# Gated delta-rule chunk loop: key–key and key–query products fused into one matmul per head over both PSUM banks, with double-buffered query weights

A Trainium2 kernel in raw Bass, reviewed for correctness before it was run.

## The reference

~~~python
import jax, jax.numpy as jnp
from jax import lax
import numpy as np
D_MODEL = 1024
BATCH = 1
SEQ = 1024
DEPTH = 1
ATTN_HEAD_DIM = 64
ATTN_HEADS_PER_GROUP = 4
ATTN_GROUPS = ((128, 1), (512, 4), (2048, 16))
N_ATTN_GROUPS = 3
ATTN_HEADS = ATTN_HEADS_PER_GROUP * N_ATTN_GROUPS
ATTN_WIDTH = ATTN_HEADS * ATTN_HEAD_DIM
ATTN_OUT_WIDTH = ATTN_HEADS_PER_GROUP * ATTN_HEAD_DIM
ATTN_BLOCK = 128
DN_HEADS = 4
DN_HEAD_DIM = 128
DN_WIDTH = DN_HEADS * DN_HEAD_DIM
DN_CONV = 4
DN_CHUNK = 64
D_FF = 2816
FFN_CONV = 3
NORM_EPS = 1e-6
IN_SIZES = (ATTN_WIDTH, ATTN_WIDTH, ATTN_WIDTH,
            3 * DN_WIDTH,
            DN_HEADS, DN_HEADS,
            DN_WIDTH,
            D_MODEL, D_MODEL)
IN_WIDTH = sum(IN_SIZES)
kernel_name = "hybrid_dilated_attn_gated_deltanet_convglu"
def rms_norm(x, w):
    x32 = x.astype(jnp.float32)
    y = x32 * lax.rsqrt(jnp.mean(x32 * x32, axis=-1, keepdims=True) + NORM_EPS)
    return (y * w.astype(jnp.float32)).astype(x.dtype)
def l2_norm(x):
    return x * lax.rsqrt(jnp.sum(x * x, axis=-1, keepdims=True) + NORM_EPS)
def causal_dwconv(x, w):
    K = w.shape[0]
    S = x.shape[1]
    xp = jnp.pad(x, ((0, 0), (K - 1, 0), (0, 0)))
    return sum(xp[:, j:j + S] * w[j] for j in range(K))
def dilated_window_attention(q, k, v, window, dilation):
    B, S, H, Dh = q.shape
    span = window // dilation
    L = S // dilation
    nb = -(-L // ATTN_BLOCK)
    Lp = nb * ATTN_BLOCK
    Bp = B * dilation
    def to_blocks(t):
        t = t.astype(jnp.float32).reshape(B, L, dilation, H, Dh).transpose(0, 2, 1, 3, 4)
        t = t.reshape(Bp, L, H, Dh)
        t = jnp.pad(t, ((0, 0), (0, Lp - L), (0, 0), (0, 0)))
        return t.reshape(Bp, nb, ATTN_BLOCK, H, Dh)
    qb, kb, vb = to_blocks(q), to_blocks(k), to_blocks(v)
    def band_keys(t):
        prev = jnp.pad(t[:, :-1], ((0, 0), (1, 0), (0, 0), (0, 0), (0, 0)))
        return jnp.concatenate([prev, t], axis=2)
    kw, vw = band_keys(kb), band_keys(vb)
    s = jnp.einsum('bnqhd,bnkhd->bnhqk', qb, kw) * (Dh ** -0.5)
    blk = jnp.arange(nb)[:, None] * ATTN_BLOCK
    qpos = blk + jnp.arange(ATTN_BLOCK)[None, :]
    kpos = blk - ATTN_BLOCK + jnp.arange(2 * ATTN_BLOCK)[None, :]
    rel = qpos[:, :, None] - kpos[:, None, :]
    valid = (rel >= 0) & (rel <= span) & (kpos[:, None, :] >= 0)
    s = jnp.where(valid[None, :, None], s, -jnp.inf)
    m = jnp.max(s, axis=-1, keepdims=True)
    p = jnp.exp(s - m)
    den = jnp.sum(p, axis=-1)
    o = jnp.einsum('bnhqk,bnkhd->bnqhd', p, vw) / jnp.swapaxes(den, 2, 3)[..., None]
    lse = jnp.swapaxes(m[..., 0] + jnp.log(den), 2, 3)
    o = o.reshape(Bp, Lp, H, Dh)[:, :L].reshape(B, dilation, L, H, Dh)
    o = o.transpose(0, 2, 1, 3, 4).reshape(B, S, H, Dh)
    lse = lse.reshape(Bp, Lp, H)[:, :L].reshape(B, dilation, L, H)
    lse = lse.transpose(0, 2, 1, 3).reshape(B, S, H)
    return o, lse
def gated_delta_rule_chunked(q, k, v, g, beta):
    B, S, H, dk = q.shape
    dv = v.shape[-1]
    C = DN_CHUNK
    N = S // C
    def chunk(t):
        return t.reshape(B, N, C, H, -1).transpose(0, 3, 1, 2, 4)
    qc, kc, vc = chunk(q), chunk(k), chunk(v)
    gc = jnp.cumsum(g.reshape(B, N, C, H).transpose(0, 3, 1, 2), axis=-1)
    bc = beta.reshape(B, N, C, H).transpose(0, 3, 1, 2)[..., None]
    kb, vb = kc * bc, vc * bc
    incl = jnp.tril(jnp.ones((C, C), dtype=bool))
    strict = jnp.tril(jnp.ones((C, C), dtype=bool), -1)
    decay = jnp.exp(jnp.where(incl, gc[..., :, None] - gc[..., None, :], -jnp.inf))
    M = jnp.where(strict, jnp.einsum('bhncd,bhnjd->bhncj', kb, kc) * decay, 0.0)
    A = jnp.eye(C, dtype=jnp.float32) + M
    rhs = jnp.concatenate([vb, kb * jnp.exp(gc)[..., None]], axis=-1)
    uw = lax.linalg.triangular_solve(A, rhs, left_side=True, lower=True, unit_diagonal=True)
    u, w = uw[..., :dv], uw[..., dv:]
    qk = jnp.einsum('bhncd,bhnjd->bhncj', qc, kc) * decay
    q_dec = qc * jnp.exp(gc)[..., None]
    k_dec = kc * jnp.exp(gc[..., -1:] - gc)[..., None]
    g_last = jnp.exp(gc[..., -1])
    def step(state, inp):
        u_i, w_i, qk_i, qd_i, kd_i, gl_i = inp
        v_new = u_i - jnp.einsum('bhcd,bhde->bhce', w_i, state)
        o_i = (jnp.einsum('bhcd,bhde->bhce', qd_i, state)
               + jnp.einsum('bhcj,bhje->bhce', qk_i, v_new))
        state = state * gl_i[..., None, None] + jnp.einsum('bhcd,bhce->bhde', kd_i, v_new)
        return state, o_i
    xs = tuple(jnp.moveaxis(t, 2, 0) for t in (u, w, qk, q_dec, k_dec, g_last))
    state0 = jnp.zeros((B, H, dk, dv), dtype=jnp.float32)
    _, o = lax.scan(step, state0, xs)
    return o.transpose(1, 0, 3, 2, 4).reshape(B, S, H, dv)
def hybrid_mixer(xn, w_in, dn_conv_w, dn_a_log, dn_dt_bias, dn_onorm_w, w_pa, w_pb, w_o):
    B, S, _ = xn.shape
    proj = xn @ w_in
    split_at = [int(i) for i in np.cumsum(IN_SIZES)[:-1]]
    aq, ak, av, dqkv, dbeta, da, dz, gate_a, gate_b = jnp.split(proj, split_at, axis=-1)
    hs = (B, S, N_ATTN_GROUPS, ATTN_HEADS_PER_GROUP, ATTN_HEAD_DIM)
    aq, ak, av = aq.reshape(hs), ak.reshape(hs), av.reshape(hs)
    outs, lses = [], []
    for gi, (window, dilation) in enumerate(ATTN_GROUPS):
        o_g, lse_g = dilated_window_attention(aq[:, :, gi], ak[:, :, gi], av[:, :, gi], window, dilation)
        outs.append(o_g)
        lses.append(lse_g)
    alpha = jax.nn.softmax(jnp.stack(lses, axis=0), axis=0)
    o_a = jnp.sum(alpha[..., None] * jnp.stack(outs, axis=0), axis=0)
    o_a = o_a.reshape(B, S, ATTN_OUT_WIDTH).astype(xn.dtype)
    dqkv = jax.nn.silu(causal_dwconv(dqkv, dn_conv_w)).astype(jnp.float32)
    dq, dk, dv = jnp.split(dqkv, 3, axis=-1)
    hd = (B, S, DN_HEADS, DN_HEAD_DIM)
    dq = l2_norm(dq.reshape(hd)) * (DN_HEAD_DIM ** -0.5)
    dk = l2_norm(dk.reshape(hd))
    dv = dv.reshape(hd)
    beta = jax.nn.sigmoid(dbeta.astype(jnp.float32))
    g = -jnp.exp(dn_a_log.astype(jnp.float32)) * jax.nn.softplus(
        da.astype(jnp.float32) + dn_dt_bias.astype(jnp.float32))
    o_b = gated_delta_rule_chunked(dq, dk, dv, g, beta)
    o_b = rms_norm(o_b, dn_onorm_w) * jax.nn.silu(dz.astype(jnp.float32).reshape(hd))
    o_b = o_b.reshape(B, S, DN_WIDTH).astype(xn.dtype)
    y = jax.nn.sigmoid(gate_a) * (o_a @ w_pa) + jax.nn.sigmoid(gate_b) * (o_b @ w_pb)
    return y @ w_o
def conv_glu_ffn(xn, w_up, conv_w, conv_b, w_down):
    h = causal_dwconv(xn @ w_up, conv_w) + conv_b
    gate, val = jnp.split(h, 2, axis=-1)
    return (jax.nn.silu(gate) * val) @ w_down
def setup_inputs(seed: int = 0) -> dict:
    key = jax.random.key(seed)
    ks = jax.random.split(key, 20)
    f32 = jnp.float32
    def nrm(k, shape, scale):
        return jax.random.normal(k, shape, f32) * scale
    dt = jnp.exp(jax.random.uniform(ks[5], (DEPTH, DN_HEADS), f32)
                 * (jnp.log(0.1) - jnp.log(0.001)) + jnp.log(0.001))
    return {
        "x": nrm(ks[0], (BATCH, SEQ, D_MODEL), 1.0),
        "norm1_w": 1.0 + nrm(ks[1], (DEPTH, D_MODEL), 0.02),
        "w_in": nrm(ks[2], (DEPTH, D_MODEL, IN_WIDTH), D_MODEL ** -0.5),
        "dn_conv_w": nrm(ks[3], (DEPTH, DN_CONV, 3 * DN_WIDTH), DN_CONV ** -0.5),
        "dn_a_log": jnp.log(jax.random.uniform(ks[4], (DEPTH, DN_HEADS), f32, 1.0, 16.0)),
        "dn_dt_bias": dt + jnp.log(-jnp.expm1(-dt)),
        "dn_onorm_w": 1.0 + nrm(ks[6], (DEPTH, DN_HEAD_DIM), 0.02),
        "w_pa": nrm(ks[7], (DEPTH, ATTN_OUT_WIDTH, D_MODEL), ATTN_OUT_WIDTH ** -0.5),
        "w_pb": nrm(ks[8], (DEPTH, DN_WIDTH, D_MODEL), DN_WIDTH ** -0.5),
        "w_o": nrm(ks[9], (DEPTH, D_MODEL, D_MODEL), D_MODEL ** -0.5),
        "norm2_w": 1.0 + nrm(ks[10], (DEPTH, D_MODEL), 0.02),
        "w_up": nrm(ks[11], (DEPTH, D_MODEL, 2 * D_FF), D_MODEL ** -0.5),
        "ffn_conv_w": nrm(ks[12], (DEPTH, FFN_CONV, 2 * D_FF), FFN_CONV ** -0.5),
        "ffn_conv_b": nrm(ks[13], (DEPTH, 2 * D_FF), 0.01),
        "w_down": nrm(ks[14], (DEPTH, D_FF, D_MODEL), D_FF ** -0.5),
        "final_norm_w": 1.0 + nrm(ks[15], (D_MODEL,), 0.02),
    }
def reference(x, norm1_w, w_in, dn_conv_w, dn_a_log, dn_dt_bias, dn_onorm_w, w_pa, w_pb, w_o,
              norm2_w, w_up, ffn_conv_w, ffn_conv_b, w_down, final_norm_w):
    for l in range(DEPTH):
        h = x + hybrid_mixer(rms_norm(x, norm1_w[l]), w_in[l], dn_conv_w[l], dn_a_log[l],
                             dn_dt_bias[l], dn_onorm_w[l], w_pa[l], w_pb[l], w_o[l])
        x = h + conv_glu_ffn(rms_norm(h, norm2_w[l]), w_up[l], ffn_conv_w[l], ffn_conv_b[l], w_down[l])
    return rms_norm(x, final_norm_w)
_drawn_inputs = setup_inputs
def setup_inputs(seed=0):
    import zlib
    import numpy as np
    out = dict(_drawn_inputs(seed))
    spreads = {}
    factors = {'norm1_w': 4.433,
     'dn_onorm_w': 7.956,
     'norm2_w': 13.966,
     'ffn_conv_b': 27.247,
     'final_norm_w': 8.183}
    for name, (base, spread) in spreads.items():
        noise = np.random.default_rng([zlib.crc32(name.encode()), seed]).standard_normal(out[name].shape)
        drawn = base * np.exp(spread * noise) if base else spread * noise
        out[name] = __import__('jax').numpy.asarray(drawn.astype(out[name].dtype))
    for name, factor in factors.items():
        out[name] = (out[name] * factor).astype(out[name].dtype)
    return out
~~~

## The kernel before

This version passed the check below.

Parts that the change does not touch are left out, as marked.

~~~python
from contextlib import ExitStack
import concourse.bass as bass
from concourse import mybir
F32 = mybir.dt.float32
F32R = mybir.dt.float32r
ALU = mybir.AluOpType
ACT = mybir.ActivationFunctionType
AX = mybir.AxisListType.X
P = 128
S = 1024
D = 1024
NT = S // P
KT = D // P
HALF = 512
EPS = 1e-6
DH = 64
AH = 4
GROUPS = ((128, 1), (512, 4), (2048, 16))
NG = len(GROUPS)
AW = NG * AH * DH
AO = AH * DH
OC = DH + 2
ATT_SCALE = DH ** -0.5
NEG = -1.0e30
NH = 4
DK = 128
DW = NH * DK
CONV = 4
BASE = 16
NBLK = P // BASE
LEVELS = (4, 5, 6)
NBR = (AO + DW) // P
FF = 2816
FT = FF // P
FCONV = 3
COL_Q, COL_K, COL_V = 0, AW, 2 * AW
COL_DN = 3 * AW
COL_BA = COL_DN + 3 * DW
COL_Z = COL_BA + 2 * NH
COL_GATE = COL_Z + DW
OL_AT, OH_AT, PRAW_AT, LAST_ROW_AT = 158880, 183456, 208288, 224672
PT_FFN = 0
PT_BIAS = FCONV * 2 * FT
PT_DN = PT_BIAS + 2 * FT
PT_N2 = PT_DN + CONV * 3 * NH
PT_COLS = PT_N2 + KT
# ... lines 47 to 72 left out
OFF_PE = ("nv", "load", "ml", "sv0", "sv1", "sv2", "ts", "tl", "ex")
def att_units():
    return [(g, i) for g in range(NG) for i in range(NT)]
FIRST_DIRECT = NT - 1
def mixer_schedule(jobs):
# ... lines 78 to 83 left out
    GAP = {"a_qk": 3, "a_pT": 2, "a_pv": 1}
# ... lines 85 to 147 left out
def build(nc, x, norm1_w, w_in, dn_conv_w, dn_a_log, dn_dt_bias, dn_onorm_w, w_pa, w_pb, w_o,
# ... lines 149 to 152 left out
    conv_d = nc.dram_tensor("conv_d", [4 * NH, P, S], F32, kind="Internal").ap()
    og_d = nc.dram_tensor("og_d", [NG, S, AH * OC], F32, kind="Internal").ap()
    ob_d = nc.dram_tensor("ob_d", [NH, P, S], F32, kind="Internal").ap()
    gate_d = nc.dram_tensor("gate_d", [2 * KT, P, S], F32, kind="Internal").ap()
    h_d = nc.dram_tensor("h_d", [S, D], F32, kind="Internal").ap()
    glu_d = nc.dram_tensor("glu_d", [FT, P, S], F32, kind="Internal").ap()
    gsum_d = nc.dram_tensor("gsum_d", [FT, P, HALF], F32, kind="Internal").ap()
    rows_d = nc.dram_tensor("rows_d", [2, NT, NH * P], F32, kind="Internal").ap()
    m_d = nc.dram_tensor("m_d", [NT, NBLK, NH, BASE, BASE], F32, kind="Internal").ap()
    t_d = nc.dram_tensor("t_d", [NT, NBLK, NH, 2, BASE, BASE], F32, kind="Internal").ap()
    with ExitStack() as top:
        top.enter_context(nc.allow_non_contiguous_dma(reason="a few small parameter rows"))
        def sem(name):
            return top.enter_context(nc.semaphore(name))
        def psum(name, cols=HALF):
            return top.enter_context(nc.psum_tensor(name, [P, cols], F32))
        def sb(ctx, name, shape, dt=F32):
            return ctx.enter_context(nc.sbuf_tensor(name, shape, dt))
# ... lines 171 to 198 left out
class UpRoom:
    def __init__(self, nc, sem, xh, xh_at, xl, xl_at, ring, s_raw, base):
        KB = 1024
        half = KT // 2
        def at(name, shape, offset, dt=F32):
            return nc.alloc_sbuf_tensor_at(name, shape, dt, offset=offset)
        self.t_at = base
# ... lines 206 to 290 left out
def load_branch_columns(eng, raw, m, w_pa2, w_pb2, loaded):
    cols = slice(m * P, (m + 1) * P)
    load_columns(eng, raw[:, 0:AO // P, :], w_pa2[:, cols], loaded)
    load_columns(eng, raw[:, AO // P:NBR, :], w_pb2[:, cols], loaded)
def norm_head(nc, sem, xd, norm1_w, norm2_w, dn_conv_w, ffn_conv_w, ffn_conv_b, ident, ones, prm, small,
              xs, xn, junk, n1w, stage, tps, prm_ps, acc, xh, xl, w_in2, ring, m_ring, s_x):
    ss, ms, rstd, mhalf = small[:, 0:8], small[:, 8:16], small[:, 16:24], small[:, 24:32]
# ... lines 298 to 354 left out
    def constants(pool):
        nc.gpsimd.memset(mhalf, -0.5).then_inc(s_id, 1)
        nc.gpsimd.memset(ones[:], 1.0).then_inc(s_id, 1)
        nc.gpsimd.memset(ident[:], 0.0).then_inc(s_id, 1)
        pool.wait_ge(s_id, 3)
# ... lines 360 to 444 left out
def product2(nc, out, w, xh, xl, halves, first, last):
    for j, xx in enumerate((xh, xl)):
        for lo, hi in halves:
            mm = nc.tensor.matmul(out[:, lo:hi], w, xx[:, lo:hi], start=first and j == 0, stop=last and j == 1)
    return mm
HALVES = ((0, HALF), (HALF, S))
def mixer(nc, sem, sb, acc, bank_ab, att_ps, ident, ones, prm, small, xh, xl, xd,
          norm1_w, norm2_w, dn_conv_w, ffn_conv_w, ffn_conv_b, w_in2, dn_a_log, dn_dt_bias, dn_onorm_w, conv_d, og_d, ob_d, gate_d, rows_d, m_d, t_d,
          w_pa2, w_pb2, ring, m_ring, g_ring, s_rows):
    bank_a, bank_b = bank_ab[:, 0:HALF], bank_ab[:, HALF:S]
    jobs = mixer_jobs()
    items = mixer_schedule(jobs)
    NJ = len(jobs)
    conv_no = count([n for n, j in enumerate(jobs) if j[0] in ("conv", "z")])
    job_no = {(kind, t): n for n, (kind, t, _) in enumerate(jobs)}
    use_a = {"kt", "kkD", "vq", "P4", "T4", "P5", "T5", "P6", "kS", "vn", "so", "ob"}
    use_b = {"vq", "T4", "T5", "T6", "kS", "so"}
    dn = [it[1:] for it in items if it[0] == "dn" and it[1] not in OFF_PE]
    dn_done = count(dn)
    a_taken = count([d for d in dn if d[0] in use_a])
    b_taken = count([d for d in dn if d[0] in use_b])
    att_no = count([it for it in items if it[0] in ("gates", "gatesum", "rowsT", "vT", "a_qk", "a_pT", "a_pv", "cmbT")])
    order = {it: n for n, it in enumerate(items)}
    direct = [("dn", "ob", c) for c in range(FIRST_DIRECT, NT)]
    ob_no = count([it for it in items if it[0] == "osplit" or it in direct])
    last_pv = ("a_pv", att_units()[-1])
    first_split = [it for it in items if it in ob_no][0]
    assert order[last_pv] < order[("cmbT", 0)] and order[("dn", "so", NT - 2)] < order[first_split]
    unit_no = count(att_units())
    stores = [u for u in att_units() for _ in range(2 if u[0] == 2 else 1)]
    o_stored = {u: 16 * (n + 1) for n, u in enumerate(stores)}
    for g in range(NG - 1):
        nxt = order[("evac", job_no[("q", 2 * g + 4)] if g + 2 < NG else job_no[("gate", 0)])]
# ... lines 478 to 484 left out
    s_acc, s_taken = sem("m_acc_done"), sem("m_acc_taken")
    s_tap0, s_tap, s_silu = sem("m_tap0"), sem("m_tap"), sem("m_silu_done")
    s_cst = [sem("m_conv_stored0"), sem("m_conv_stored1")]
    s_sqr, s_ssq, s_ssum, s_rr = sem("m_squares"), sem("m_ssq_summed"), sem("m_ssq_read"), sem("m_norms")
    s_atpe, s_attk = sem("m_att_filled"), sem("m_att_taken")
    s_bact, s_link, s_gready = sem("m_gate_act"), sem("m_dve_link"), sem("m_gates_ready")
    s_dn, s_a, s_b = sem("m_dn_filled"), sem("m_bank_a_taken"), sem("m_bank_b_taken")
    s_ckqk, s_ckv, s_ckz = [sem("m_chunk_qk0"), sem("m_chunk_qk1")], sem("m_chunk_v"), sem("m_chunk_z")
    s_rst, s_rl = s_rows[4], s_rows[5]
    s_gu, s_dtm, s_scale = sem("m_gu"), sem("m_decay_masked"), sem("m_row_scales")
    s_md, s_ml, s_sol, s_ts, s_tl = (sem("m_blocks_stored"), sem("m_blocks_loaded"), sem("m_blocks_solved"),
                                     sem("m_inverse_stored"), sem("m_inverse_loaded"))
    s_ex, s_osq = sem("m_inverse_spread"), sem("m_o_squares")
    s_ov, s_on = sem("m_o_variance"), sem("m_o_normed")
    s_obst = sem("m_ob_stored")
    s_nm, s_p, s_o, s_ost = sem("m_neg_max"), sem("m_probs"), sem("m_o_ready"), sem("m_o_stored")
    s_cl = [sem("m_cmb_loaded0"), sem("m_cmb_loaded1")]
    s_cd, s_ce, s_co = sem("m_cmb_diff"), sem("m_cmb_exp"), sem("m_cmb_out")
    s_oah, s_obh, s_obl = sem("m_oa_high"), sem("m_ob_high"), sem("m_ob_low")
    s_ostage = [sem("m_o_staged0"), sem("m_o_staged1")]
    s_gate = [sem("g_gates_loaded0"), sem("g_gates_loaded1")]
    s_gst = [sem("m_gate_stored0"), sem("m_gate_stored1")]
    with ExitStack() as ctx:
        rows_at = [nc.sbuf_base + j * D * 4 for j in range(3)]
        U = sb(ctx, "U", [P, P])
        Ls = sb(ctx, "Ls", [P, P])
        lmask = sb(ctx, "lmask", [P, len(LEVELS), P])
        bmask = sb(ctx, "bmask", [P, NBLK])
        amask = sb(ctx, "amask", [P, 2 * P])
        dmask = sb(ctx, "dmask", [P, P])
        onw = sb(ctx, "onw", [P, 1])
        alog = sb(ctx, "alog", [P, NH])
        dtb = sb(ctx, "dtb", [P, NH])
        g_all = sb(ctx, "g_all", [P, NT, NH])
# ... lines 519 to 530 left out
        sol = sb(ctx, "sol", [P, 2, BASE, BASE])
        prod = sb(ctx, "prod", [P, 512])
        tc = sb(ctx, "tc", [P, NH, 2, BASE])
        O = sb(ctx, "O", [P, AH, OC])
        assert nc.sbuf_base >= rows_at[-1] + D * 4
        mx = sb(ctx, "mx", [P, 2, AH])
        cbs2 = [sb(ctx, f"cbs{j}", [P, 4, NG, AH]) for j in range(2)]
        cbm2 = [sb(ctx, f"cbm{j}", [P, 4, AH]) for j in range(2)]
        rows_at.append(nc.sbuf_base)
        ckqk1 = sb(ctx, "ckqk1", [P, 2 * NH, P])
        rows_at.append(nc.sbuf_base)
        ckv, ckz = sb(ctx, "ckv", [P, NH, P]), sb(ctx, "ckz", [P, NH, P])
        rows_at.append(nc.sbuf_base)
        oo = sb(ctx, "d_o_on", [P, 2, NH, P])
        o1, on = oo[:, 0], oo[:, 1]
        rows_at.append(nc.sbuf_base)
        PT = sb(ctx, "PT", [P, AH * 2, P])
        gates_at = nc.sbuf_base
        XB, vb, KQd, DTr, Pb, X1, Ub, St = (
            sb(ctx, "d_" + name, [P, NH, P]) for name in
            ("kb_kbT", "vb_R", "KQd", "DTr", "P", "T_vn", "U", "S"))
        y_at = nc.sbuf_base
        kd1, WT1 = sb(ctx, "d_kd1", [P, NH, P]), sb(ctx, "d_WT1", [P, NH, P])
        assert y_at == gates_at + 4 * S * 4 and nc.sbuf_base == y_at + S * 4
        ol_at = nc.sbuf_base
        WT0, kd0 = sb(ctx, "d_WT0", [P, NH, P]), sb(ctx, "d_kd0", [P, NH, P])
        ckqk = [sb(ctx, "ckqk0", [P, 2 * NH, P]), ckqk1]
        kd, WT = [kd0, kd1], [WT0, WT1]
        assert nc.sbuf_base == ol_at + 2 * S * 4
        V = [sb(ctx, f"V{j}", [P, NT, AH, DH + 1]) for j in range(2)]
        vt = sb(ctx, "vt", [P, S])
        sc = sb(ctx, "sc", [P, AH, 2 * P])
        with ExitStack() as early:
            cs = sb(early, "cs", [P, 2, S])
            so = sb(early, "so", [P, 2, S])
            sqb = sb(early, "sqb", [P, S])
            bas = sb(early, "bas", [P, S])
            bat = sb(early, "bat", [P, 6, NT, 2 * NH])
# ... lines 569 to 571 left out
        qk = [sb(ctx, "qk0", [P, 4, S])]
        praw_at = nc.sbuf_base
        assert praw_at >= oh_at + NBR * S * 4
        qk.append(sb(ctx, "qk1", [P, 4, S]))
        rows_at.append(nc.sbuf_base)
        stage_o = sb(ctx, "o_stage", [P, 2, NH, P])
        Um = nc.alloc_sbuf_tensor_at("Um", [P, P], F32, offset=rows_at[-1])
# ... lines 579 to 589 left out
        def bc(ap):
            return ap.unsqueeze(2).to_broadcast([P, NH, P])
        def bh(ap):
            return ap.unsqueeze(1).to_broadcast([P, NH, P])
        xs = [qk[i // 4][:, i % 4, :] for i in range(NT)]
        xn = [sc[:].rearrange("p a c -> p (a c)"), PT[:].rearrange("p a c -> p (a c)")]
        n1w = oo[:].rearrange("p a h c -> p (a h c)")
        stage = V[0][:].rearrange("p i h c -> p (i h c)")[0:2 * FT, 0:9 * P].rearrange("p (j c) -> p j c", c=P)
        (h_sync, h_scalar, h_consts, h_powers, h_vector, h_tensor), s_prm, s_ident = norm_head(
            nc, sem, xd, norm1_w, norm2_w, dn_conv_w, ffn_conv_w, ffn_conv_b, ident, ones, prm, small,
            xs, xn, vt[:], n1w, stage, [att_ps[:, :], bank_ab[:, :]], acc[1][:, HALF:HALF + PT_COLS], acc,
            xh, xl, w_in2, ring, m_ring, s_rows)
        A4 = bank_a[:, :].rearrange("p (h c) -> p h c", h=NH)
        B4 = bank_b[:, :].rearrange("p (h c) -> p h c", h=NH)
        att0 = att_ps[:, 0:HALF]
        att4 = att_ps[:, :].rearrange("p (h c) -> p h c", h=AH)
        def dilated(ap, g):
            return ap.rearrange("p (l r) -> p r l", r=GROUPS[g][1])
        def residues(ap, g):
            return ap.rearrange("p (r l) -> p r l", r=GROUPS[g][1])
        def key_tiles(g, i):
            if (g == 0 and i) or (g == 1 and i % 2):
                return [i - 1, i]
            return [i]
        def slot(h):
            return 2 * (h % 2) + h // 2
        def x_sync(sp):
# ... lines 617 to 633 left out
            def load_spread(c):
                if c:
                    sp.wait_ge(s_gu, 2 * c - 1)
                    sp.wait_ge(s_a, a_taken[("kt", c - 1)])
                sp.dma_start(spread, rows_d[:, c, :].rearrange("j (h t) -> j h t", h=NH).unsqueeze(0)
                             .to_broadcast([P, 2, NH, P])).then_inc(s_rl, 16)
            for it in items:
# ... lines 641 to 643 left out
                if kind == "silu":
                    n, t = it[1], jobs[it[1]][1]
                    sp.wait_ge(s_silu, conv_no[n])
                    sp.dma_start(conv_d[t], so[:, conv_no[n] % 2, :]).then_inc(s_cst[conv_no[n] % 2], 16)
                if kind == "evac" and jobs[it[1]][0] == "z":
                    n, t = it[1], jobs[it[1]][1]
                    sp.wait_ge(s_taken, n + 1)
                    sp.dma_start(conv_d[3 * NH + t], so[:, conv_no[n] % 2, :]).then_inc(s_cst[conv_no[n] % 2], 16)
                    if t == NH - 1:
                        for j in range(2):
                            sp.wait_ge(s_cst[j], 16 * 2 * NH)
                        load_chunk(ckz, 3 * NH, NH, 0, s_ckz)
                if kind == "rowsT":
                    sp.wait_ge(s_attk, att_no[("gatesum",)])
                    sp.wait_ge(s_attk, att_no[it])
                    for j in range(2):
                        sp.dma_start(rows_d[j].rearrange("c (h t) -> (c h) t", t=P), rows_t[j][0:NT * NH, :]
                                     ).then_inc(s_rst, 16)
                if kind == "dn":
                    name, c = it[1:]
                    if name == "load":
                        sp.wait_ge(s_rst, 48)
                        load_spread(0)
                        for j in range(2):
                            sp.wait_ge(s_cst[j], 16 * 3 * NH // 2)
                        for j in range(2):
                            load_chunk(ckqk[j], 0, 2 * NH, j, s_ckqk[j])
                        load_chunk(ckv, 2 * NH, NH, 0, s_ckv)
                    if name == "kkD":
                        sp.wait_ge(s_a, a_taken[(name, c)])
                        for b in range(NBLK):
                            own = slice(b * BASE, (b + 1) * BASE)
                            sp.dma_start(m_d[c, b].rearrange("h j i -> j h i"), WT[c % 2][own, :, own]).then_inc(s_md, 16)
                        if c + 1 < NT:
                            load_spread(c + 1)
                    if name == "ml":
                        sp.wait_ge(s_md, 16 * NBLK * (c + 1))
                        if c:
                            sp.wait_ge(s_sol, c)
# ... lines 683 to 693 left out
                    if name == "T5" and c + 1 < NT:
                        sp.wait_ge(s_dn, dn_done[("vq", c)])
                        load_chunk(ckv, 2 * NH, NH, c + 1, s_ckv)
                    if name == "T6" and c + 2 < NT:
                        sp.wait_ge(s_dn, dn_done[("kS", c)])
                        load_chunk(ckqk[c % 2], 0, 2 * NH, c + 2, s_ckqk[c % 2])
                    if name == "kS" and c:
                        if c <= FIRST_DIRECT:
                            sp.wait_ge(s_obst, 16 * c)
                        else:
                            sp.wait_ge(s_obl, ob_no[("dn", "ob", c - 1)])
                        load_chunk(ckz, 3 * NH, NH, c, s_ckz)
                    if name == "ob" and c < FIRST_DIRECT:
                        sp.wait_ge(s_a, a_taken[(name, c)])
                        sp.dma_start(ob_d[:, :, c * P:(c + 1) * P].rearrange("h p c -> p h c"),
                                     ckz[:]).then_inc(s_obst, 16)
# ... lines 710 to 734 left out
                if kind == "oload":
                    c = it[1]
                    if c == 0:
                        sp.wait_ge(s_gu, 2 * NT - 1)
                        sp.wait_ge(s_a, a_taken[("kt", NT - 1)])
                    sp.wait_ge(s_obst, 16 * (c + 1))
                    if c >= 2:
# ... lines 742 to 744 left out
                if kind == "gload":
                    m = it[1]
                    sp.wait_ge(s_a, a_taken[("so", NT - 1)])
                    sp.wait_ge(s_gst[m], 16 * (KT // 2 + 1))
                    sp.dma_start(gates[:, m], gate_d.rearrange("(j m) p c -> m p j c", j=2)[m]
                                 ).then_inc(s_gate[m], 16)
        def x_gpsimd(pool):
            g = nc.gpsimd
            steps = 0
            h_consts(pool)
            def step(ins):
                nonlocal steps
                steps += 1
                ins.then_inc(s_const, 1)
                pool.wait_ge(s_const, steps)
            step(g.memset(U[:], 1.0))
# ... lines 761 to 810 left out
            for it in items:
# ... lines 812 to 822 left out
                if kind == "silu" and jobs[it[1]][1] < 2 * NH:
                    n, t = it[1], jobs[it[1]][1]
                    pool.wait_ge(s_silu, conv_no[n])
                    if t:
                        pool.wait_ge(s_ssq, t)
                    g.tensor_tensor(sqb[:], so[:, conv_no[n] % 2, :], so[:, conv_no[n] % 2, :],
                                    ALU.mult).then_inc(s_sqr, 1)
                if kind == "rnorm":
# ... lines 831 to 835 left out
                    pool.wait_ge(s_rr, 2)
                    g.tensor_tensor(rq2[:], rqs[:], rqs[:], ALU.mult).then_inc(s_rr, 1)
                    pool.wait_ge(s_rr, 3)
                    g.tensor_scalar(rq2[:], rq2[:], 1.0 / DK, 0.0, ALU.mult, ALU.add).then_inc(s_rr, 1)
                if kind == "dn":
                    name, c = it[1:]
                    if name == "kt":
                        pool.wait_ge(s_rl, 16 * (c + 2))
                        if c:
                            pool.wait_ge(s_a, a_taken[("vq", c - 1)])
                        g.tensor_tensor(DTr[:], bh(amask[:, 0:P]), spread[:, 0], ALU.subtract).then_inc(s_gu, 1)
                    if name == "kkD":
                        pool.wait_ge(s_gu, 2 * c + 2)
                        g.tensor_tensor(DTr[:], DTr[:], bc(rr[:, 1, :, c]), ALU.mult).then_inc(s_dtm, 1)
                    if name == "ex":
                        pool.wait_ge(s_tl, 16 * NBLK * (c + 1))
                        if c:
                            pool.wait_ge(s_dn, dn_done[("so", c - 1)])
                        for w, full in enumerate((X1, Ub)):
                            g.tensor_tensor(full[:].rearrange("p h (b i) -> p h b i", b=NBLK),
                                            tc[:, :, w, :].unsqueeze(2).to_broadcast([P, NH, NBLK, BASE]),
                                            bmask[:].unsqueeze(1).unsqueeze(3).to_broadcast([P, NH, NBLK, BASE]),
                                            ALU.mult).then_inc(s_ex, 1)
                    if name == "so":
                        pool.wait_ge(s_b, b_taken[(name, c)])
                        if c:
                            pool.wait_ge(s_dn, dn_done[("ob", c - 1)])
                        g.tensor_tensor(on[:], o1[:], o1[:], ALU.mult).then_inc(s_osq, 1)
                    if name == "T4" and c:
# ... lines 865 to 867 left out
                if it in ob_no:
                    c = it[-1]
                    source = stage_o[:, c % 2] if kind == "osplit" else ckz[:]
                    if it == first_split:
                        pool.wait_ge(s_dn, dn_done[("so", NT - 2)])
                    pool.wait_ge(s_obh, ob_no[it])
                    g.tensor_tensor(b_part(ol, c), source, b_part(oh, c).bitcast(F32),
                                    ALU.subtract).then_inc(s_obl, 1)
        def x_scalar(act):
            g = nc.scalar
            h_scalar(act)
            for it in items:
# ... lines 880 to 890 left out
                if kind == "evac":
# ... lines 892 to 905 left out
                    if jk == "z":
                        m = conv_no[n]
                        act.wait_ge(s_cst[m % 2], 16 * ((m - 1) // 2))
                        g.activation(so[:, m % 2, :], a[:], ACT.Silu).then_inc(s_taken, 1)
                    if jk in ("q", "k"):
                        grp = t // 2
# ... lines 912 to 930 left out
                if kind == "silu":
                    n, m = it[1], conv_no[it[1]]
                    act.wait_ge(s_taken, n + 1)
                    if m > 2:
                        act.wait_ge(s_cst[m % 2], 16 * ((m - 1) // 2))
                        act.wait_ge(s_sqr, min(m - 2, 2 * NH))
                    g.activation(so[:, m % 2, :], cs[:, m % 2, :], ACT.Silu).then_inc(s_silu, 1)
                if kind == "gates":
                    act.wait_ge(s_small, 48)
# ... lines 940 to 956 left out
                if kind == "dn":
                    name, c = it[1:]
                    if name == "kkD":
                        act.wait_ge(s_gu, 2 * c + 1)
                        for h in range(NH):
                            ins = g.activation(DTr[:, h, :], DTr[:, h, :], ACT.Exp, bias=g_all[:, c, h:h + 1])
                        ins.then_inc(s_gu, 1)
                    if name == "vn":
                        act.wait_ge(s_dn, dn_done[(name, c)])
                        g.activation(X1[:], A4, ACT.Copy).then_inc(s_a, 1)
                if kind == "a_qk":
                    grp, i = it[1]
# ... lines 969 to 989 left out
                if it in ob_no:
# ... lines 991 to 995 left out
                    else:
                        act.wait_ge(s_a, a_taken[it[1:]])
                    source = stage_o[:, c % 2] if kind == "osplit" else ckz[:]
                    g.activation(b_part(oh, c), source, ACT.Copy).then_inc(s_obh, 1)
        def x_vector(dve):
# ... lines 1001 to 1003 left out
            dve.wait_ge(s_ident, 1)
            def link(ins):
                nonlocal links
                links += 1
                ins.then_inc(s_link, 1)
                dve.wait_ge(s_link, links)
            def variance(c):
# ... lines 1011 to 1018 left out
            def strided(ap, start, *dims):
                return bass.AP(tensor=ap.tensor, offset=ap.offset + start, ap=[list(ap.ap[0]), *map(list, dims)])
            def solve(part, c):
                if part == 0:
                    dve.wait_ge(s_ml, 16 * (c + 1))
# ... lines 1024 to 1038 left out
                else:
                    link(g.tensor_tensor(pr, strided(t_, diag, [BASE, half], [0, half], [1, half]),
                                         strided(t_, half * BASE, [0, half], [1, half], [BASE, half]), ALU.mult))
                    link(g.reduce_sum(low, pr, AX))
                    g.tensor_copy(sol[0:NBLK * NH, 1].rearrange("p j i -> p i j"), t_).then_inc(s_sol, 1)
            g.tensor_tensor(fold[:], ident[:, 0:2 * NH], ident[:, 2 * NH:4 * NH], ALU.add).then_inc(s_fold, 1)
            for it in items:
# ... lines 1046 to 1048 left out
                if kind == "evac" and jobs[it[1]][0] == "conv":
# ... lines 1050 to 1053 left out
                    for j in range(1, CONV):
# ... lines 1055 to 1057 left out
                        if j < CONV - 1:
                            ins.then_inc(s_tap, 1)
                            dve.wait_ge(s_tap, (CONV - 2) * (m - 1) + j)
                        else:
                            ins.then_inc(s_taken, 1)
                if kind == "rnorm":
                    dve.wait_ge(s_ssq, 2 * NH)
# ... lines 1065 to 1091 left out
                if kind == "dn":
# ... lines 1093 to 1101 left out
                    dve.wait_ge(s_dn, dn_done[(name, c)])
                    if name == "kt":
                        if c == 0:
                            dve.wait_ge(s_scale, 1)
                        dve.wait_ge(s_rl, 16 * (c + 2))
                        g.tensor_tensor(XB[:], ckqk[c % 2][:, NH:2 * NH, :], spread[:, 1], ALU.mult)
                        if c >= 2:
                            dve.wait_ge(s_dn, dn_done[("so", c - 2)])
                        g.tensor_tensor(kd[c % 2][:], A4, bc(ekr[:, c, :]), ALU.mult).then_inc(s_a, 1)
                    if name == "kkD":
                        dve.wait_ge(s_dtm, c + 1)
                        if c >= 2:
                            dve.wait_ge(s_md, 16 * NBLK * (c - 1))
                        g.tensor_tensor(WT[c % 2][:], A4, DTr[:], ALU.mult).then_inc(s_a, 1)
                    if name == "vq":
                        g.tensor_tensor(KQd[:], A4, DTr[:], ALU.mult).then_inc(s_a, 1)
                        g.tensor_tensor(vb[:], B4, bc(beta[:, c, :]), ALU.mult).then_inc(s_b, 1)
                    if name[0] == "P":
                        g.tensor_tensor(Pb[:], A4, bh(lmask[:, LEVELS.index(int(name[1])), :]), ALU.mult).then_inc(s_a, 1)
                    if name[0] == "T":
                        g.tensor_tensor(Ub[:], Ub[:], B4, ALU.add).then_inc(s_b, 1)
                        if (name, c) in a_taken:
                            g.tensor_tensor(X1[:], X1[:], A4, ALU.add).then_inc(s_a, 1)
                    if name == "kS":
                        dve.wait_ge(s_dn, dn_done[("P6", c)])
                        for h in range(NH):
                            ins = g.scalar_tensor_tensor(vb[:, h, :], A4[:, h, :], nbe[:, c, h:h + 1], vb[:, h, :],
                                                         ALU.mult, ALU.add)
                        ins.then_inc(s_a, 1)
                        if c:
                            dve.wait_ge(s_on, 3 * c)
                        g.tensor_tensor(o1[:], B4, bc(eg[:, c, :]), ALU.mult).then_inc(s_b, 1)
                    if name == "so":
                        for h in range(NH):
                            ins = g.scalar_tensor_tensor(St[:, h, :], St[:, h, :], egl[:, c, h:h + 1], A4[:, h, :],
                                                         ALU.mult, ALU.add)
                        ins.then_inc(s_a, 1)
                        dve.wait_ge(s_b, b_taken[("kS", c)])
                        g.tensor_tensor(o1[:], o1[:], B4, ALU.add).then_inc(s_b, 1)
                    if name == "ob":
                        dve.wait_ge(s_ckz, 16 * (c + 1))
                        g.scalar_tensor_tensor(ckz[:], A4, onw[:, 0:1], ckz[:], ALU.mult,
                                               ALU.mult).then_inc(s_a, 1)
                if kind == "vT":
                    t = it[1]
# ... lines 1147 to 1149 left out
                if kind == "a_qk":
# ... lines 1151 to 1155 left out
                    g.tensor_tensor(sc[:, :, 0:nk], att4[:, :, 0:nk],
                                    mask.unsqueeze(1).to_broadcast([P, AH, nk]), ALU.add).then_inc(s_attk, 1)
                    dve.wait_ge(s_attk, att_no[it])
                    link(g.reduce_max(mx[:, 0, :], sc[:, :, 0:nk], AX))
# ... lines 1160 to 1202 left out
        def x_tensor(pe):
            t_ = nc.tensor
            h_tensor(pe)
            def each_head(out4, lhs, rhs, transpose=False):
                for h in range(NH):
                    r = ident[:] if rhs is None else rhs[:, h, :]
# ... lines 1209 to 1213 left out
            for it in items:
# ... lines 1215 to 1255 left out
                if kind == "rowsT":
                    pe.wait_ge(s_scale, 1)
                    t_.matmul(att0[0:NT * NH, 0:P], nbr[:].rearrange("p c h -> p (c h)"), ident[:], start=True,
                              stop=True).then_inc(s_atpe, 1)
                if kind == "vT":
                    pe.wait_ge(s_taken, job_no[("v", it[1])] + 1)
# ... lines 1262 to 1292 left out
                if kind == "cmbT":
                    pe.wait_ge(s_co, it[1] + 1)
                    for j in range(2):
                        last = t_.transpose(att0[:, j * P:(j + 1) * P], ocb[:, j * P:(j + 1) * P], ident[:])
                    last.then_inc(s_atpe, 1)
                if kind == "dn" and it[1] not in OFF_PE:
                    name, c = it[1:]
                    key = (name, c)
                    qc, kc = ckqk[c % 2][:, 0:NH, :], ckqk[c % 2][:, NH:2 * NH, :]
                    if key in a_taken and a_taken[key] > 1:
                        pe.wait_ge(s_a, a_taken[key] - 1)
                    if key in b_taken and b_taken[key] > 1:
                        pe.wait_ge(s_b, b_taken[key] - 1)
                    if name == "kt":
                        if c == 0:
                            pe.wait_ge(s_ssum, 1)
                            pe.wait_ge(s_masks, 1)
                        pe.wait_ge(s_ckqk[c % 2], 16 * (c // 2 + 1))
                        last = each_head(A4, kc, None, True)
                    if name == "kkD":
                        pe.wait_ge(s_a, a_taken[("kt", c)])
                        last = each_head(A4, kc, XB)
                    if name == "vq":
                        pe.wait_ge(s_ckv, 16 * (c + 1))
                        each_head(A4, kc, qc)
                        last = each_head(B4, ckv, None, True)
                    if name[0] == "P":
                        pe.wait_ge(s_ex, 2 * c + 2)
                        if name != "P4":
                            pe.wait_ge(s_a, a_taken[(f"T{int(name[1]) - 1}", c)])
                        last = each_head(A4, WT[c % 2], X1)
                    if name[0] == "T":
                        pe.wait_ge(s_a, a_taken[("P" + name[1:], c)])
                        if key in a_taken:
                            each_head(A4, Ub, Pb)
                        last = each_head(B4, Pb, Ub)
                    if name == "kS":
                        if c:
                            pe.wait_ge(s_a, a_taken[("so", c - 1)])
                        each_head(A4, kc, St)
                        last = each_head(B4, qc, St)
                    if name == "vn":
                        pe.wait_ge(s_b, b_taken[(f"T{LEVELS[-1]}", c)])
                        pe.wait_ge(s_a, a_taken[("kS", c)])
                        last = each_head(A4, Ub, vb)
                    if name == "so":
                        pe.wait_ge(s_a, a_taken[("vn", c)])
                        each_head(A4, kd[c % 2], X1)
                        last = each_head(B4, KQd, X1)
                    if name == "ob":
                        pe.wait_ge(s_on, 3 * (c + 1))
                        last = each_head(A4, on, None, True)
                    last.then_inc(s_dn, 1)
    mixed = (x_sync, x_scalar, x_gpsimd, x_vector, x_tensor)
    assert (ol_at, oh_at, praw_at, rows_at[-1]) == (OL_AT, OH_AT, PRAW_AT, LAST_ROW_AT)
    places = (rows_at, y_at, praw_at, gates, oh, ol)
    ready = (s_taken, s_attk, att_no[("cmbT", NT - 1)], s_obl, len(ob_no), s_gst, s_co, s_gate)
    return mixed, places, ready
def merge_and_project(nc, sem, acc, every, ident, small, prm, xh, xl, w_pa2, w_pb2, w_o2, places, ready,
                      gate_d, xd, h_d, w_up2, ring, g_ring, u_ring, ups):
    ss, ms, rstd, mhalf = small[:, 0:8], small[:, 8:16], small[:, 16:24], small[:, 24:32]
    NA, NB = AO // P, DW // P
    NW = NBR
    PAIR = 2
# ... lines 1357 to 1361 left out
    NJ = len(mixer_jobs())
# ... lines 1363 to 1648 left out
def ffn(nc, sem, sb, mixed, merged, merged_banks, acc, bank_ab, att_ps, every, prm, small, xh, xl, w_up2, w_dn2, h_d, glu_d, gsum_d, final_norm_w,
# ... lines 1650 to 1656 left out
    NHALF = D // HALF
    LAST = FT - 1
    NP = 7
    KH = FT // 2
    NTH = NT // 2
    TAIL = 3
    RING = 4
    NS = NP * KH
# ... lines 1665 to 1680 left out
    HQ = ("00", "01", "10", "11")
# ... lines 1682 to 1684 left out
    KB = 1024
# ... lines 1686 to 1733 left out
    with nc.Block() as block:
# ... lines 1735 to 1925 left out
        def _(dve):
            x_vector(dve)
            m_vector(dve)
            def taps(t, j):
                dve.wait_ge(s_tap0, 2 * t + 1 + j)
                for tap in (1, 2):
# ... lines 1932 to 1934 left out
                    if tap == 1:
                        ins.then_inc(s_tap, 1)
                        dve.wait_ge(s_tap, 2 * t + 1 + j)
                    else:
                        ins.then_inc(s_taken, 1)
            def gated(t):
                dve.wait_ge(s_taken, 2 * t + 2)
# ... lines 1942 to 1945 left out
            def mix(t, n):
# ... lines 1947 to 1953 left out
                to, full, part = [(ups.two, ups.one, d), (ups.three, ups.two, b), (ups.four, ups.two, x),
                                  (x, ups.three, x), (a, ups.one, a), (b, ups.four, b), (d, ups.three, d)][n]
                nc.vector.tensor_tensor(to, full, part, ALU.add).then_inc(s_mix, 1)
            def glu_sum(t):
                first, second = ups.glu[:, 0, :], ups.glu[:, 1, :]
# ... lines 1959 to 1998 left out
            def add(p, i):
# ... lines 2000 to 2004 left out
                for name in mine:
# ... lines 2006 to 2014 left out
                    else:
                        part = bank
                    nc.vector.tensor_tensor(to, to, part, ALU.add).then_inc(s_sum, 1)
            def mean_square(st):
                dve.wait_ge(s_sq, square_no[1, st])
# ... lines 2020 to 2086 left out
        def _(pe):
# ... lines 2088 to 2130 left out
            def bank_free(p, i):
                if p < 2:
                    pe.wait_ge(s_taken, 2 * (LAST - 1 + p) + 1 + i // 2)
                else:
                    last = [n for key, n in add_no.items() if key[0:2] == (p - 2, i)]
                    pe.wait_ge(s_sum, max(last))
                    if p == 2:
                        pe.wait_ge(s_one, LAST + i + 1)
# ... lines 2139 to 2159 left out
_OUTS = [((1, S, D), "float32")]
_INS = ["x", "norm1_w", "w_in", "dn_conv_w", "dn_a_log", "dn_dt_bias", "dn_onorm_w", "w_pa", "w_pb", "w_o",
        "norm2_w", "w_up", "ffn_conv_w", "ffn_conv_b", "w_down", "final_norm_w"]
def kernel(**inputs):
# ... lines 2164 to 2169 left out
    for name in _INS:
        a = _np.ascontiguousarray(inputs[name])
        arrays[f"in_{name}_dram"] = a
        args.append(nc.dram_tensor(f"in_{name}_dram", a.shape, _mybir.dt.from_np(a.dtype), kind="ExternalInput").ap())
    for i, (shape, dtype) in enumerate(_OUTS):
        dt = _mybir.dt.from_np(_np.dtype(dtype))
        args.append(nc.dram_tensor(f"out_{i}_dram", shape, dt, kind="ExternalOutput").ap())
# ... lines 2177 to 2180 left out
~~~

## The change

The key–key product of `kkD` and the key–query product of `vq` share the stationary operand `kc`. The change issues them as one 256-column matmul per head, whose moving operand is a two-block strided view over `XB` and the chunk's queries, and whose result spreads over banks A and B. `KQd` is now produced in `kkD`, ahead of the previous chunk's `so`, so it gets a second home for odd chunks in the spent `U`/`Ls`, a free tail of SBUF and `ones`. `WT` gets its own count on the idle `s_rst`, so that the block stores start before `KQd` is finished.

~~~diff
--- before.py
+++ after.py
@@ -456,14 +456,15 @@
     items = mixer_schedule(jobs)
     NJ = len(jobs)
     conv_no = count([n for n, j in enumerate(jobs) if j[0] in ("conv", "z")])
     job_no = {(kind, t): n for n, (kind, t, _) in enumerate(jobs)}
-    use_a = {"kt", "kkD", "vq", "P4", "T4", "P5", "T5", "P6", "kS", "vn", "so", "ob"}
+    use_a = {"kt", "kkD", "P4", "T4", "P5", "T5", "P6", "kS", "vn", "so", "ob"}
     use_b = {"vq", "T4", "T5", "T6", "kS", "so"}
     dn = [it[1:] for it in items if it[0] == "dn" and it[1] not in OFF_PE]
     dn_done = count(dn)
     a_taken = count([d for d in dn if d[0] in use_a])
     b_taken = count([d for d in dn if d[0] in use_b])
+    b_emptied = {d: sum(e[0] in use_b for e in dn[0:n]) for n, d in enumerate(dn) if d[0] == "kkD"}
     att_no = count([it for it in items if it[0] in ("gates", "gatesum", "rowsT", "vT", "a_qk", "a_pT", "a_pv", "cmbT")])
     order = {it: n for n, it in enumerate(items)}
     direct = [("dn", "ob", c) for c in range(FIRST_DIRECT, NT)]
     ob_no = count([it for it in items if it[0] == "osplit" or it in direct])
@@ -490,8 +491,9 @@
     s_bact, s_link, s_gready = sem("m_gate_act"), sem("m_dve_link"), sem("m_gates_ready")
     s_dn, s_a, s_b = sem("m_dn_filled"), sem("m_bank_a_taken"), sem("m_bank_b_taken")
     s_ckqk, s_ckv, s_ckz = [sem("m_chunk_qk0"), sem("m_chunk_qk1")], sem("m_chunk_v"), sem("m_chunk_z")
     s_rst, s_rl = s_rows[4], s_rows[5]
+    s_wt, wt_base = s_rst, 48
     s_gu, s_dtm, s_scale = sem("m_gu"), sem("m_decay_masked"), sem("m_row_scales")
     s_md, s_ml, s_sol, s_ts, s_tl = (sem("m_blocks_stored"), sem("m_blocks_loaded"), sem("m_blocks_solved"),
                                      sem("m_inverse_stored"), sem("m_inverse_loaded"))
     s_ex, s_osq = sem("m_inverse_spread"), sem("m_o_squares")
@@ -505,8 +507,9 @@
     s_gate = [sem("g_gates_loaded0"), sem("g_gates_loaded1")]
     s_gst = [sem("m_gate_stored0"), sem("m_gate_stored1")]
     with ExitStack() as ctx:
         rows_at = [nc.sbuf_base + j * D * 4 for j in range(3)]
+        sums_at = nc.sbuf_base
         U = sb(ctx, "U", [P, P])
         Ls = sb(ctx, "Ls", [P, P])
         lmask = sb(ctx, "lmask", [P, len(LEVELS), P])
         bmask = sb(ctx, "bmask", [P, NBLK])
@@ -536,8 +539,9 @@
         mx = sb(ctx, "mx", [P, 2, AH])
         cbs2 = [sb(ctx, f"cbs{j}", [P, 4, NG, AH]) for j in range(2)]
         cbm2 = [sb(ctx, f"cbm{j}", [P, 4, AH]) for j in range(2)]
         rows_at.append(nc.sbuf_base)
+        ckqk_at = {1: nc.sbuf_base}
         ckqk1 = sb(ctx, "ckqk1", [P, 2 * NH, P])
         rows_at.append(nc.sbuf_base)
         ckv, ckz = sb(ctx, "ckv", [P, NH, P]), sb(ctx, "ckz", [P, NH, P])
         rows_at.append(nc.sbuf_base)
@@ -545,18 +549,35 @@
         o1, on = oo[:, 0], oo[:, 1]
         rows_at.append(nc.sbuf_base)
         PT = sb(ctx, "PT", [P, AH * 2, P])
         gates_at = nc.sbuf_base
-        XB, vb, KQd, DTr, Pb, X1, Ub, St = (
+        XB, vb, KQd0, DTr, Pb, X1, Ub, St = (
             sb(ctx, "d_" + name, [P, NH, P]) for name in
             ("kb_kbT", "vb_R", "KQd", "DTr", "P", "T_vn", "U", "S"))
         y_at = nc.sbuf_base
         kd1, WT1 = sb(ctx, "d_kd1", [P, NH, P]), sb(ctx, "d_WT1", [P, NH, P])
         assert y_at == gates_at + 4 * S * 4 and nc.sbuf_base == y_at + S * 4
         ol_at = nc.sbuf_base
         WT0, kd0 = sb(ctx, "d_WT0", [P, NH, P]), sb(ctx, "d_kd0", [P, NH, P])
+        ckqk_at[0] = nc.sbuf_base
         ckqk = [sb(ctx, "ckqk0", [P, 2 * NH, P]), ckqk1]
         kd, WT = [kd0, kd1], [WT0, WT1]
+        span_at = ckqk_at[1]
+        span = nc.alloc_sbuf_tensor_at("kb_q", [P, (ckqk_at[0] - span_at) // (4 * P) + NH, P], F32, offset=span_at)
+        def keys_and_queries(c, h):
+            key, query = (gates_at - span_at) // (4 * P), (ckqk_at[c % 2] - span_at) // (4 * P)
+            a, b = min(key, query), max(key, query)
+            return span[:, a + h:b + h + 1:b - a, :]
+        def place_of(c):
+            return (0, 1) if ckqk_at[c % 2] > gates_at else (1, 0)
+        KQd1 = nc.alloc_sbuf_tensor_at("KQd_odd", [P, 2, P], F32, offset=sums_at)
+        KQd2 = nc.alloc_sbuf_tensor_at("KQd_odd2", [P, 1, P], F32, offset=LAST_ROW_AT + 4 * S)
+        KQd_parts = [[(slice(0, NH), KQd0[:])],
+                     [(slice(0, 2), KQd1[:]), (slice(2, 3), KQd2[:]), (slice(3, 4), ones[:].unsqueeze(1))]]
+        def weights_of(c, h):
+            for heads, part in KQd_parts[c % 2]:
+                if heads.start <= h < heads.stop:
+                    return part[:, h - heads.start, :]
         assert nc.sbuf_base == ol_at + 2 * S * 4
         V = [sb(ctx, f"V{j}", [P, NT, AH, DH + 1]) for j in range(2)]
         vt = sb(ctx, "vt", [P, S])
         sc = sb(ctx, "sc", [P, AH, 2 * P])
@@ -600,8 +621,9 @@
             xs, xn, vt[:], n1w, stage, [att_ps[:, :], bank_ab[:, :]], acc[1][:, HALF:HALF + PT_COLS], acc,
             xh, xl, w_in2, ring, m_ring, s_rows)
         A4 = bank_a[:, :].rearrange("p (h c) -> p h c", h=NH)
         B4 = bank_b[:, :].rearrange("p (h c) -> p h c", h=NH)
+        AB = bank_ab[:, :].rearrange("p (h j c) -> p h j c", h=NH, j=2)
         att0 = att_ps[:, 0:HALF]
         att4 = att_ps[:, :].rearrange("p (h c) -> p h c", h=AH)
         def dilated(ap, g):
             return ap.rearrange("p (l r) -> p r l", r=GROUPS[g][1])
@@ -669,9 +691,9 @@
                         for j in range(2):
                             load_chunk(ckqk[j], 0, 2 * NH, j, s_ckqk[j])
                         load_chunk(ckv, 2 * NH, NH, 0, s_ckv)
                     if name == "kkD":
-                        sp.wait_ge(s_a, a_taken[(name, c)])
+                        sp.wait_ge(s_wt, wt_base + c + 1)
                         for b in range(NBLK):
                             own = slice(b * BASE, (b + 1) * BASE)
                             sp.dma_start(m_d[c, b].rearrange("h j i -> j h i"), WT[c % 2][own, :, own]).then_inc(s_md, 16)
                         if c + 1 < NT:
@@ -841,9 +863,9 @@
                     name, c = it[1:]
                     if name == "kt":
                         pool.wait_ge(s_rl, 16 * (c + 2))
                         if c:
-                            pool.wait_ge(s_a, a_taken[("vq", c - 1)])
+                            pool.wait_ge(s_a, a_taken[("kkD", c - 1)])
                         g.tensor_tensor(DTr[:], bh(amask[:, 0:P]), spread[:, 0], ALU.subtract).then_inc(s_gu, 1)
                     if name == "kkD":
                         pool.wait_ge(s_gu, 2 * c + 2)
                         g.tensor_tensor(DTr[:], DTr[:], bc(rr[:, 1, :, c]), ALU.mult).then_inc(s_dtm, 1)
@@ -1111,11 +1133,14 @@
                     if name == "kkD":
                         dve.wait_ge(s_dtm, c + 1)
                         if c >= 2:
                             dve.wait_ge(s_md, 16 * NBLK * (c - 1))
-                        g.tensor_tensor(WT[c % 2][:], A4, DTr[:], ALU.mult).then_inc(s_a, 1)
+                        key, query = place_of(c)
+                        g.tensor_tensor(WT[c % 2][:], AB[:, :, key, :], DTr[:], ALU.mult).then_inc(s_wt, 1)
+                        for heads, part in KQd_parts[c % 2]:
+                            ins = g.tensor_tensor(part, AB[:, heads, query, :], DTr[:, heads, :], ALU.mult)
+                        ins.then_inc(s_a, 1)
                     if name == "vq":
-                        g.tensor_tensor(KQd[:], A4, DTr[:], ALU.mult).then_inc(s_a, 1)
                         g.tensor_tensor(vb[:], B4, bc(beta[:, c, :]), ALU.mult).then_inc(s_b, 1)
                     if name[0] == "P":
                         g.tensor_tensor(Pb[:], A4, bh(lmask[:, LEVELS.index(int(name[1])), :]), ALU.mult).then_inc(s_a, 1)
                     if name[0] == "T":
@@ -1310,12 +1335,15 @@
                         pe.wait_ge(s_ckqk[c % 2], 16 * (c // 2 + 1))
                         last = each_head(A4, kc, None, True)
                     if name == "kkD":
                         pe.wait_ge(s_a, a_taken[("kt", c)])
-                        last = each_head(A4, kc, XB)
+                        if b_emptied[key]:
+                            pe.wait_ge(s_b, b_emptied[key])
+                        for h in range(NH):
+                            last = t_.matmul(AB[:, h, :, :], kc[:, h, :], keys_and_queries(c, h), start=True, stop=True)
                     if name == "vq":
                         pe.wait_ge(s_ckv, 16 * (c + 1))
-                        each_head(A4, kc, qc)
+                        pe.wait_ge(s_a, a_taken[("kkD", c)])
                         last = each_head(B4, ckv, None, True)
                     if name[0] == "P":
                         pe.wait_ge(s_ex, 2 * c + 2)
                         if name != "P4":
@@ -1337,9 +1365,10 @@
                         last = each_head(A4, Ub, vb)
                     if name == "so":
                         pe.wait_ge(s_a, a_taken[("vn", c)])
                         each_head(A4, kd[c % 2], X1)
-                        last = each_head(B4, KQd, X1)
+                        for h in range(NH):
+                            last = t_.matmul(B4[:, h, :], weights_of(c, h), X1[:, h, :], start=True, stop=True)
                     if name == "ob":
                         pe.wait_ge(s_on, 3 * (c + 1))
                         last = each_head(A4, on, None, True)
                     last.then_inc(s_dn, 1)
~~~

## The check

The check is the build for the chip, then a run in the instruction-level simulator with its race detector on. The run must end, and the outputs must be finite and agree with the reference within bounds. The ways it can end:

A. it passes
B. a data race: two accesses to the same memory (SBUF, PSUM or DRAM) that nothing orders, a PSUM bank conflict among them
C. a semaphore race: a wait that different increments can meet, or an increment or clear that is not ordered with a wait and can change what the wait sees
D. deadlock or hang: instructions wait on each other for ever, whether the build finds the cycle, the simulator stops, or the run times out
E. NaN or inf turns up in an output or on the way
F. wrong values: finite, but they differ from the reference by more than the check allows
G. a read of memory that was never written or still holds another tile's data, or an access out of bounds
H. the build refuses the kernel: no space, an operand or instruction that the hardware rules do not allow, or a check of the builder such as low-precision accumulation
I. the chip stops the program with an error

## The review, before the run

**Operand view.** From `ckqk1` to `XB` lie `ckqk1`, `ckv`+`ckz`, `oo` and `PT`, four times 4096 bytes, so the key block index is 32. `ckqk0` lies 16384+4096+4096 bytes past `gates_at`, so its query index is 80.
- Odd c: blocks h and h+32, query first. `place_of` gives (1, 0).
- Even c: blocks 32+h and 80+h, key first. `place_of` gives (0, 1).

Each slice yields exactly two blocks. Steps of 4096 and 6144 elements stay inside the row of `span`. Queries occupy `0:NH` of `ckqk`, so `ckqk_at` is the right base.

**PSUM shape.** `AB[:, h, :, :]` is 256 fp32 columns at 256h. Heads 0 and 1 are in bank A, heads 2 and 3 in bank B, and none crosses a bank. Each product is a single start/stop matmul, so clearing the written bits for a neighbouring head harms nothing.

**Bank A counts.** `vq` leaves `use_a`, and its DVE `s_a` increment is removed. `kkD` still increments `s_a` once, on the last `KQd` part. No visible `a_taken[("vq", ...)]` remains; Pool's `kt` now uses `kkD`.

**Bank B counts.** `kkD` is not in `use_b`. Before filling, PE waits `b_emptied`, the number of B users earlier in `dn`. All of those precede it in DVE order too, so no cycle arises.

After `kkD`, the next B writer must wait for DVE's reads.
- T4, T5, `kS` and `so` are in `use_a`, so `a_taken[key] - 1` includes the `kkD`.
- `vq` waits `a_taken[("kkD", c)]` explicitly.
- T6 is the exception. It waits only for P6 in A and its B predecessor.

A `kkD(c+1)` between P6(c) and T6(c), and after T6's B predecessor, would therefore race. The schedule is not visible. However, `kkD(c+1)` feeds store, load, three solve parts, store, load and `ex`, all needed before P4(c+1), so an earlier slot is much likelier. This is the place that deserves the least trust.

**`DTr`.** Pool rewrites it in `kt(c)` after `a_taken[("kkD", c - 1)]`. Both readers, `WT` and `KQd`, now sit in that item, so this is sufficient.

**`KQd` reuse.** `so(c)` reads parity c%2. The next writer is `kkD(c+2)`, and its DVE wait on `s_dn` covers `so(c)`. `so` waits for `vn` in `s_a`, which is later than the `KQd` writes.

**Borrowed memory.**
- `U` and `Ls` are two adjacent 512-byte tensors, apparently finished with `gatesum` before `load`. The first odd write is `kkD(1)`, ordered through PE and `s_dn`.
- `ones` is not passed to the merge or FFN stages, and its visible use is early.
- `KQd_odd2` runs from 228768 to 229280, below the 229376 bytes per partition that the Trainium skill's SBUF page gives. It starts right after `stage_o`; nothing shown lives there.
- The merge's row loads over `sums_at` must already wait for P6(7) because of `lmask`. `ready` semaphores that can prove this (among them the full `s_obl` count and `s_gate`) also lie past `so(7)`.

**`s_wt` on `s_rst`.** Two row stores give 32 and the earlier row load apparently 16, matching `wait_ge(s_rst, 48)`. DVE's first increment follows SP's wait through `load_spread(0)` and `s_rl`, so counts run from 49 to 56 without mixing with DMA increments. `WT` completes before its increment, and P4 is covered by the later `s_a`.

**Deadlock.** Every new wait points to an earlier `dn` item, or from SP to DVE within the same item.

**Numerics.** The products, the decay factor and fp32 are unchanged. Shapes of the three odd parts, [P,2,P], [P,1,P] and [P,1,P], match their head slices, provided `ones` is [P,P].

Chances: A 68%, B 13%, C 4%, D 3%, E 1%, F 3%, G 2%, H 5%, I 1%.

Forecast: A

## The result

The version read memory that it had not written, or went out of bounds.

~~~text
RuntimeError: Attempt to read data for sbuf tensor kb_q_84 (id: 98) accessed memory that's potentially conflicting with
  - d_kb_kbT (line 170, 
~~~

## The repair

A later version passed the same check. Against the failing version:

~~~diff
--- before.py
+++ after.py
@@ -535,42 +535,45 @@
         prod = sb(ctx, "prod", [P, 512])
         tc = sb(ctx, "tc", [P, NH, 2, BASE])
         O = sb(ctx, "O", [P, AH, OC])
         assert nc.sbuf_base >= rows_at[-1] + D * 4
         mx = sb(ctx, "mx", [P, 2, AH])
         cbs2 = [sb(ctx, f"cbs{j}", [P, 4, NG, AH]) for j in range(2)]
         cbm2 = [sb(ctx, f"cbm{j}", [P, 4, AH]) for j in range(2)]
         rows_at.append(nc.sbuf_base)
         ckqk_at = {1: nc.sbuf_base}
-        ckqk1 = sb(ctx, "ckqk1", [P, 2 * NH, P])
+        sb(ctx, "ckqk1", [P, 2 * NH, P])
         rows_at.append(nc.sbuf_base)
         ckv, ckz = sb(ctx, "ckv", [P, NH, P]), sb(ctx, "ckz", [P, NH, P])
         rows_at.append(nc.sbuf_base)
         oo = sb(ctx, "d_o_on", [P, 2, NH, P])
         o1, on = oo[:, 0], oo[:, 1]
         rows_at.append(nc.sbuf_base)
         PT = sb(ctx, "PT", [P, AH * 2, P])
         gates_at = nc.sbuf_base
-        XB, vb, KQd0, DTr, Pb, X1, Ub, St = (
+        _, vb, KQd0, DTr, Pb, X1, Ub, St = (
             sb(ctx, "d_" + name, [P, NH, P]) for name in
             ("kb_kbT", "vb_R", "KQd", "DTr", "P", "T_vn", "U", "S"))
         y_at = nc.sbuf_base
         kd1, WT1 = sb(ctx, "d_kd1", [P, NH, P]), sb(ctx, "d_WT1", [P, NH, P])
         assert y_at == gates_at + 4 * S * 4 and nc.sbuf_base == y_at + S * 4
         ol_at = nc.sbuf_base
         WT0, kd0 = sb(ctx, "d_WT0", [P, NH, P]), sb(ctx, "d_kd0", [P, NH, P])
         ckqk_at[0] = nc.sbuf_base
-        ckqk = [sb(ctx, "ckqk0", [P, 2 * NH, P]), ckqk1]
+        sb(ctx, "ckqk0", [P, 2 * NH, P])
         kd, WT = [kd0, kd1], [WT0, WT1]
         span_at = ckqk_at[1]
-        span = nc.alloc_sbuf_tensor_at("kb_q", [P, (ckqk_at[0] - span_at) // (4 * P) + NH, P], F32, offset=span_at)
+        span = nc.alloc_sbuf_tensor_at("kb_q", [P, (ckqk_at[0] - span_at) // (4 * P) + 2 * NH, P], F32, offset=span_at)[:]
+        key_tile, qk_tile = (gates_at - span_at) // (4 * P), [(ckqk_at[j] - span_at) // (4 * P) for j in range(2)]
+        XB = span[:, key_tile:key_tile + NH, :]
+        ckqk = [span[:, qk_tile[j]:qk_tile[j] + 2 * NH, :] for j in range(2)]
         def keys_and_queries(c, h):
-            key, query = (gates_at - span_at) // (4 * P), (ckqk_at[c % 2] - span_at) // (4 * P)
+            key, query = key_tile, qk_tile[c % 2]
             a, b = min(key, query), max(key, query)
             return span[:, a + h:b + h + 1:b - a, :]
         def place_of(c):
             return (0, 1) if ckqk_at[c % 2] > gates_at else (1, 0)
         KQd1 = nc.alloc_sbuf_tensor_at("KQd_odd", [P, 2, P], F32, offset=sums_at)
         KQd2 = nc.alloc_sbuf_tensor_at("KQd_odd2", [P, 1, P], F32, offset=LAST_ROW_AT + 4 * S)
         KQd_parts = [[(slice(0, NH), KQd0[:])],
                      [(slice(0, 2), KQd1[:]), (slice(2, 3), KQd2[:]), (slice(3, 4), ones[:].unsqueeze(1))]]
         def weights_of(c, h):
~~~

## Which parts matter

Each of these was run through the same check:

- only the part of the repair at lines 562 to 567 (from `ckqk = [sb(ctx, "ckqk0", [P, 2 * NH, P]), ckqk1]`) of the failing version: passed the check

## Why

**The fault.** The new matmul reads its moving operand through a tensor that nothing writes. The change allocates a third name over memory that already has owners: `span = nc.alloc_sbuf_tensor_at("kb_q", ... offset=span_at)`. The only use of `span` is the read in `keys_and_queries`, which the `kkD` matmul takes as its moving operand.

The data arrives under other names:
- The scaled keys are written by `g.tensor_tensor(XB[:], ckqk[c % 2][:, NH:2 * NH, :], spread[:, 1], ALU.mult)`. `XB` is the tensor `d_kb_kbT`.
- The queries arrive through `load_chunk(ckqk[j], 0, 2 * NH, j, s_ckqk[j])`, under the names `ckqk0` and `ckqk1`.

**How the message follows.** The key block index in `span` is (4096 + 4096 + 4096 + 4096 bytes) / 512 = 32, so blocks 32 to 35 are exactly the bytes of `d_kb_kbT`. For h = 0 in an even chunk the slice takes blocks 32 and 80; in an odd chunk it takes 0 and 32. Either way one block belongs to `XB` and the other to a `ckqk` buffer. The simulator finds a read for `kb_q_84` on memory held by `d_kb_kbT` and refuses it. Every `kkD` matmul reads this way, so the first one issued is enough to fail.

Order is not at issue. The keys are ready before the matmul through `pe.wait_ge(s_a, a_taken[("kt", c)])`, and the message names a conflict of tensors, not a missing wait.

**What removes it.** The run of the repair's part at lines 562 to 567 alone passed, so that part decides. In it:
- `XB = span[:, key_tile:key_tile + NH, :]` and `ckqk = [span[:, qk_tile[j]:qk_tile[j] + 2 * NH, :] for j in range(2)]` make every write and read through `XB` or `ckqk` use `kb_q`.
- The size grows from `+ NH` to `+ 2 * NH` blocks, because the whole of `ckqk0`, keys included, must now fit: 88 blocks where there were 84.
- `key_tile` and `qk_tile` hold the old arithmetic, and `keys_and_queries` merely reads them.

Dropping the name `ckqk1` and replacing `XB` by `_` in the tuple are tidying. In the partial run those names were still bound, and `XB` was rebound afterwards. The `sb` calls remain because they reserve the space.

**Cure or silence.** The repair moves no byte: block 32 is still `gates_at`, and the `ckqk` bases are unchanged. No wait changes either. It cures the ownership that the simulator tracks. The repaired version agreeing with the reference indicates that addresses and order were already right.

In the repaired version the even view still steps over `DTr`, written before the read under its own name. This suggests that the checker goes by the bytes touched, not by the whole extent of the view.

**Not settled.** The message is cut after `(line 170, `, so it does not show whether a `ckqk` buffer was listed too, nor which chunk and head stopped. Rebinding `XB` alone, with `ckqk` left under its old names, was not run.

## On a chip

Probably only the checker objects. By the code, `span` addresses the same bytes that `XB` and `ckqk` fill, and the existing waits order them; the Trainium skill's SBUF page describes an operand as a start address with steps and counts, with no tensor name in it. No chip run is shown.

## The review in hindsight

The miss is in the paragraph on the operand view. It computed the block indices 32 and 80 correctly, then added "Steps of 4096 and 6144 elements stay inside the row of `span`." That shows the addresses are right and assumes that right addresses are enough. It never asked under which tensor those bytes had been written.

A search for writers of `span` would have shown the fault before any run. There are none: the name occurs in the allocation and in the slice returned by `keys_and_queries`. Both halves of each slice are written as `XB[:]` or through `ckqk`, which are separate tensors that stay in use. A read through a tensor with no writer is a plain sign of case G, which was given 2%.

The section on borrowed memory looked at `KQd_odd`, `KQd_odd2` and `ones`. Those are written and read through the same handle, and they passed unchanged in the repaired version. The place named as least trusted, T6 in bank B, also passed there, with none of its lines or waits changed by the repair.

## What to carry to other kernels

When a change lays a new tensor over existing ones so that a single access pattern can reach several buffers, list the writers of the new name. If there are none, the simulator can refuse the first read, however correct the offsets and waits are. Allocate the wide tensor once and take the smaller buffers as slices of it, so that writes and reads share one handle; make it large enough for all that those slices cover, and keep the bytes of those slices reserved, as the `sb` calls do here.
